# A change to a kernel

A Trainium2 kernel in Tile. Each change is traced through the code before it is run; then its result is given, and at the end why.

## The inputs

From the reference program:

~~~python
D_MODEL = 1024
BATCH = 1
SEQ = 512
DEPTH = 1
MIX_WIDTH = D_MODEL
GLA_HEADS = 4
GLA_DV = MIX_WIDTH // 2 // GLA_HEADS
GLA_DK = GLA_DV // 2
GLA_GATE_RANK = 16
GLA_GATE_NORM = 16.0
GLA_CHUNK = 64
SWA_HEAD_DIM = 64
SWA_Q_HEADS = MIX_WIDTH // 2 // SWA_HEAD_DIM
SWA_KV_HEADS = 2
SWA_BLOCK = 128
SWA_WINDOW = 128
REL_BUCKETS = 32
REL_MAX_DIST = 128
D_FF = 4 * D_MODEL
NORM_EPS = 1e-6
COL_SIZES = (
    GLA_HEADS * GLA_DK,
    GLA_HEADS * GLA_DK,
    GLA_HEADS * GLA_DV,
    GLA_HEADS * GLA_DV,
    2 * GLA_GATE_RANK,
    SWA_Q_HEADS * SWA_HEAD_DIM,
    SWA_KV_HEADS * SWA_HEAD_DIM,
    SWA_KV_HEADS * SWA_HEAD_DIM,
)
IN_COLS = int(sum(COL_SIZES))
SPLITS = [int(s) for s in np.cumsum(COL_SIZES)[:-1]]
DEPTH_2 = 2
HEAD_DIM = 64
Q_HEADS = 8
KV_HEADS = 2
GROUP = Q_HEADS // KV_HEADS
ATTN_WIDTH = Q_HEADS * HEAD_DIM
KV_WIDTH = KV_HEADS * HEAD_DIM
WINDOW = 128
BLOCK = 128
POOL_WIDTH = D_MODEL - ATTN_WIDTH
POOL_WINDOWS = (2, 4, 8, 16)
CONV_K = 31
def setup_inputs(seed=0):
    out = dict(first_inputs(seed))
    for name, value in second_inputs(seed + 1).items():
        if name != "x":
            out[name + "_2"] = value
    return out
def setup_inputs(seed=0):
    import zlib
    import numpy as np
    out = dict(_drawn_inputs(seed))
    spreads = {}
    factors = {'gla_norm': 2.888,
     'swa_sink': 64.0,
     'norm_mix_post': 2.937,
     'norm_mlp_pre': 10.244,
     'norm_mlp_post': 13.203,
     'a_sinks_2': 24.874,
     'c_dw_b_2': 15.511,
     'c_ln_b_2': 48.02,
     'pre_norm_2': 2.671,
     'post_norm_2': 11.351,
     'b_pool_scale_2': 3.141,
     'c_ln_g_2': 18.327}
    for name, (base, spread) in spreads.items():
        noise = np.random.default_rng([zlib.crc32(name.encode()), seed]).standard_normal(out[name].shape)
        drawn = base * np.exp(spread * noise) if base else spread * noise
        out[name] = __import__('jax').numpy.asarray(drawn.astype(out[name].dtype))
    for name, factor in factors.items():
        out[name] = (out[name] * factor).astype(out[name].dtype)
    return out
~~~

## The kernel

This version passes the check below. Parts that the changes do not touch are left out, as marked.

~~~python
from contextlib import ExitStack
import concourse.bass as bass
import concourse.tile as tile
from concourse import mybir
from concourse._compat import with_exitstack
F32 = mybir.dt.float32
F32R = mybir.dt.float32r
U32 = mybir.dt.uint32
AF = mybir.ActivationFunctionType
ALU = mybir.AluOpType
AX = mybir.AxisListType
PSUM = bass.MemoryType.PSUM
DRAM = bass.MemoryType.DRAM
T = 512
D = 1024
EPS = 1e-6
PARTS = ((0, 256), (256, 256))
POOL_CONV = (0, 3)
C_IDENT, C_MF, C_MB, C_EDGE, C_SCAN = 0, 128, 256, 384, 448
C_CONST = 960
C_ALIBI = 2048
PSUM_BANKS = {"acc": 2, "s": 2, "tp": 2, "o": 1, "m": 1}
class Net:
    def __init__(self, ctx, tc):
        self.tc, self.nc = tc, tc.nc
        p = lambda name, bufs, **kw: ctx.enter_context(tc.tile_pool(name=name, bufs=bufs, **kw))
        self.const = p("const", 1)
        self.big = p("big", 13)
        self.wp = p("wp", 3)
        self.whp = p("whp", 4)
        self.tp = p("tp", 17)
        self.small = p("small", 4)
        self.dram = p("dram", 1, space=DRAM)
        self.psp = {t: p("ps_" + t, n, space=PSUM) for t, n in PSUM_BANKS.items()}
    def b8(self, dt=F32, name="b8"):
        return self.big.tile([128, 4, T], dt, tag="b8", name=name)
    def t2(self, shape=(128, T), dt=F32, name="t2"):
        return self.tp.tile(list(shape), dt, tag="t2", name=name)
    def ps(self, tag, shape=(128, T), name=None):
        return self.psp[tag].tile(list(shape), F32, tag=tag, name=name or "ps_" + tag)
    def xbuf(self):
        return Act([self.b8(F32R, "xh0"), self.b8(F32R, "xh1")], [self.b8(F32R, "xl0"), self.b8(F32R, "xl1")])
    def split_into(self, hi, lo, src):
        nc = self.nc
        nc.scalar.activation(out=hi, in_=src, func=AF.Copy)
        nc.vector.tensor_tensor(out=lo, in0=src, in1=hi.bitcast(F32), op=ALU.subtract)
    def unit(self, loads, width=256, paired=False):
        nc = self.nc
        with self.tc.high_priority():
            raw = self.wp.tile([128, 4, width], F32, tag="w", name="w")
            for dst, src in loads(raw):
                nc.sync.dma_start(out=dst, in_=src)
            hi = self.whp.tile([128, 4, width], F32R, tag="wh", name="wh")
            lo = self.whp.tile([128, 4, width], F32R, tag="wl", name="wl")
            if paired:
                split = lambda t, f: [t.rearrange(f, v=2, j=2)[:, :, :, i, :] for i in range(2)]
                rv = split(raw, "p k (v j d) -> p k v j d")
                hv, lv = (split(t, "p k (j v d) -> p k v j d") for t in (hi, lo))
            else:
                rv, hv, lv = [raw], [hi], [lo]
            for r, h, l in zip(rv, hv, lv):
                nc.scalar.activation(out=h, in_=r, func=AF.Copy)
                nc.vector.tensor_tensor(out=l, in0=r, in1=h.bitcast(F32), op=ALU.subtract)
        return hi, lo
    def slab(self, w, c0, r0=0, width=256, rows="n", cols="n"):
        us = []
        for kh in range(2):
            a = r0 + kh * 512
            def loads(raw, kh=kh, a=a):
                if rows == f"m{kh}":
                    for kv in range(2):
                        yield raw[kv * 64:(kv + 1) * 64], w[
                            a + kv * 256:a + (kv + 1) * 256, c0:c0 + width
                        ].rearrange("(j d) c -> d j c", d=64)
                elif cols == "p":
                    for kv in range(2):
                        yield raw[:, :, kv * 128:(kv + 1) * 128], w[
                            a:a + 512, c0 + kv * 256:c0 + kv * 256 + 128
                        ].rearrange("(k p) c -> p k c", p=128)
                else:
                    yield raw, w[a:a + 512, c0:c0 + width].rearrange("(k p) c -> p k c", p=128)
            us.append(self.unit(loads, width, cols == "p"))
        return us
    def fm(self, us, i, x, t0=0, nt=T, width=128):
        nc = self.nc
        ps = self.ps("acc", [width, nt])
        n = 0
        for k in range(8):
            hi, lo = us[k // 4]
            xh, xl = x.hi(k, t0, nt), x.lo(k, t0, nt)
            for a, b in ((hi, xh), (hi, xl), (lo, xh)):
                nc.tensor.matmul(out=ps, lhsT=a[:, k % 4, i * width:(i + 1) * width], rhs=b, start=n == 0, stop=n == 23)
                n += 1
        return ps
    def tm(self, us, x, tb, width=256):
        nc = self.nc
        ps = self.ps("acc", [128, width])
        n = 0
        for k in range(8):
            hi, lo = us[k // 4]
            xh, xl = x.hi(k, tb * 128, 128), x.lo(k, tb * 128, 128)
            for a, b in ((xh, hi), (xh, lo), (xl, hi)):
                nc.tensor.matmul(out=ps, lhsT=a, rhs=b[:, k % 4, :], start=n == 0, stop=n == 23)
                n += 1
        return ps
class Act:
    def __init__(self, h, l):
        self.h, self.l = h, l
    def hi(self, k, t0=0, nt=T):
        return self.h[k // 4][:, k % 4, t0:t0 + nt]
    def lo(self, k, t0=0, nt=T):
        return self.l[k // 4][:, k % 4, t0:t0 + nt]
class Norm:
    def __init__(self, net, eng=None):
        self.net, self.acc, self.seen = net, net.t2(name="nacc"), set()
        self.eng = eng or net.nc.vector
    def add(self, src, t0, nt):
        net, nc = self.net, self.net.nc
        acc = self.acc[:, t0:t0 + nt]
        first = [p for p in PARTS if t0 <= p[0] < t0 + nt and p not in self.seen]
        self.seen.update(first)
        if first:
            nc.scalar.activation(out=acc, in_=src, func=AF.Square)
        else:
            sq = net.t2([128, nt], name="sq")
            nc.scalar.activation(out=sq, in_=src, func=AF.Square)
            self.eng.tensor_tensor(out=acc, in0=acc, in1=sq, op=ALU.add)
    def finish(self, t0, nt):
        st = colsum(self.net, self.acc[:, t0:t0 + nt], nt)
        return spread(self.net, rsqrt_cols(self.net, st, nt // 128, 1.0 / D), nt)
def colsum(net, src, nt):
    nc = net.nc
    n = nt // 128
    st = net.ps("m", [128, n], name="st")
    for i in range(n):
        nc.tensor.matmul(out=st[:, i:i + 1], lhsT=src[:, i * 128:(i + 1) * 128], rhs=net.ones[:, 0:1],
                         start=True, stop=True)
    return st
def rsqrt_cols(net, src, n, scale):
    nc = net.nc
    r = net.small.tile([128, n], F32, tag=f"r{n}", name="r")
    nc.scalar.activation(out=r, in_=src, func=AF.Sqrt, scale=scale, bias=net.eps[:, 0:1])
    nc.vector.reciprocal(out=r, in_=r)
    return r
def spread(net, r, nt):
    nc = net.nc
    rb = net.ps("tp", [128, nt], name="rb")
    for i in range(nt // 128):
        nc.tensor.matmul(out=rb[:, i * 128:(i + 1) * 128], lhsT=r[:, i:i + 1].to_broadcast([128, 128]),
                         rhs=net.ident, start=True, stop=True)
    return rb
def attention(net, q, kt, v, bias, sink, nsink, span, done):
    nc = net.nc
    def scores(n, kv):
# ... lines 155 to 158 left out
        nm, den, es = (net.small.tile([128, 4], F32, tag=t, name=t) for t in ("nm", "den", "es"))
# ... lines 160 to 174 left out
        return ls, den, es, kb0, w
    def sums(n, kv, o, st):
        ls, den, es, kb0, w = st
        r = slice(kv * 64, kv * 64 + 64)
# ... lines 179 to 194 left out
    st = scores(*units[0])
    yield
    o = None
    for i, (n, kv) in enumerate(units):
# ... lines 199 to 205 left out
        yield
        st = nxt
def weave(main, side, per):
    due = 0.0
    for step in main:
        step()
        due += per
        while due >= 1.0:
            next(side, None)
            due -= 1.0
    for _ in side:
        pass
@with_exitstack
def net_kernel(ctx: ExitStack, tc: tile.TileContext, a, consts, onehot, out):
    nc = tc.nc
    net = Net(ctx, tc)
    const, small = net.const, net.small
    sync, pool = nc.sync, nc.gpsimd
    al = slice(0, 128)
    cs = const.tile([128, C_CONST], F32, name="cs")
    x_t = [net.b8(name="x_t"), net.b8(name="x_t")]
    x_d = a["x"][0]
    xv = [x_t[tb // 2].rearrange("p a t -> p (a t)")[:, (tb % 2) * D:(tb % 2 + 1) * D] for tb in range(4)]
    names = [("norm_mix_pre", a["norm_mix_pre"][0:1, :]), ("norm_mix_post", a["norm_mix_post"][0:1, :]),
# ... lines 230 to 232 left out
             ("ln_g", a["c_ln_g_2"][0:1, :]), ("ln_b", a["c_ln_b_2"][0:1, :])]
    rows0 = net.t2([8, 128], name="rows0")
    nc.scalar.dma_start(out=cs[:, C_IDENT:C_IDENT + 128], in_=consts[:, C_IDENT:C_IDENT + 128])
    nc.scalar.dma_start(out=rows0, in_=names[0][1].rearrange("o (k p) -> (o k) p", p=128))
    for tb in range(4):
        sync.dma_start(out=xv[tb], in_=x_d[tb * 128:(tb + 1) * 128, :])
    net.ident = cs[:, C_IDENT:C_IDENT + 128]
# ... lines 240 to 243 left out
    net.ones = const.tile([128, 2], F32, name="ones")
    nc.vector.memset(net.ones, 1.0)
    net.eps = const.tile([128, 1], F32, name="eps")
    nc.vector.memset(net.eps, EPS)
    vec = const.tile([128, 96], F32, name="vec")
# ... lines 249 to 255 left out
    ss = const.tile([128, 4], F32, name="ss")
    X = net.xbuf()
    xp = [net.ps(t, name="xT") for t in ("acc", "acc", "s", "s", "tp", "tp", "o", "m")]
    for tb in range(4):
# ... lines 260 to 262 left out
        gk = g("norm_mix_pre", k)
# ... lines 264 to 266 left out
    for tb in range(4):
        sq = net.big.tile([128, D], F32, tag="b8", name="sqx")
        nc.scalar.activation(out=sq, in_=xv[tb], func=AF.Square, accum_out=ss[:, tb:tb + 1])
    r0 = const.tile([128, 4], F32, name="r0")
# ... lines 271 to 274 left out
    nc.scalar.activation(out=rb, in_=rbp, func=AF.Copy)
    w_in = a["w_in"][0]
    us_kv = net.slab(w_in, 2080)
    rows = net.t2([88, 128], name="rows")
    pool.dma_start(out=cs[:, 128:C_CONST], in_=consts[:, 128:C_CONST])
    for i, (nm, ap) in enumerate(names[1:]):
# ... lines 281 to 287 left out
    rel = const.tile([33, 8], F32, name="rel")
# ... lines 289 to 294 left out
    line = net.t2([8, 512], name="line")
    nc.vector.tensor_copy(out=line, in_=lps)
    line_d = net.dram.tile([8, 512], F32, name="line_d")
    pool.dma_start(out=line_d, in_=line)
    bias_t = const.tile([128, 8 * 384], F32, name="bias_t")
    bias = [bias_t[:, kv * 1536:(kv + 1) * 1536].rearrange("p (j s) -> p j s", j=4) for kv in range(2)]
# ... lines 301 to 303 left out
    def sinks(ap, nm):
        s = const.tile([128, 8], F32, name=nm)
        pool.dma_start(out=s, in_=ap.to_broadcast([128, 8]))
        ns = const.tile([128, 8], F32, name=nm + "n")
        nc.vector.tensor_scalar(out=ns, in0=s, scalar1=-1.0, scalar2=None, op0=ALU.mult)
        return s, ns
    sink1, nsink1 = sinks(a["swa_sink"][0:1, :], "sk1")
    gnorm = const.tile([128, 128], F32, name="gnorm")
    pool.dma_start(out=gnorm, in_=a["gla_norm"][0:1, :].to_broadcast([128, 128]))
    taps = const.tile([128, 8, 32], F32, name="taps")
# ... lines 314 to 316 left out
    pool.dma_start(out=wg[16:32, :, 64:128], in_=a["w_gate_up_bwd"][0].rearrange("r (h d) -> r h d", h=4))
    def scaled(dst, ps, t0=0, nt=T, scale=None, mul=None):
        m = (mul if mul is not None else rb)[:, t0:t0 + nt]
        if scale is None:
            nc.vector.tensor_tensor(out=dst, in0=ps, in1=m, op=ALU.mult)
        else:
            nc.vector.scalar_tensor_tensor(out=dst, in0=ps, scalar=scale, in1=m, op0=ALU.mult, op1=ALU.mult)
    def v_tok(vt):
        vps = net.ps("tp", [128, 4, 128], name="vps")
        for tb in range(4):
            nc.tensor.transpose(vps[:, tb, :], vt[:, tb * 128:(tb + 1) * 128], net.ident)
        v = net.t2([128, 4, 128], name="vs")
        nc.scalar.activation(out=v, in_=vps, func=AF.Copy)
        return v
# ... lines 331 to 336 left out
        us = net.slab(w_in, 1568 + sl * 128, cols="p")
# ... lines 338 to 342 left out
    M = net.xbuf()
    def done1(n, o):
        tt = slice(n * 128, n * 128 + 128)
        o = o[:, :, ::-1]
        nc.scalar.activation(out=M.h[1][:, :, tt], in_=o, func=AF.Copy)
        nc.vector.tensor_tensor(out=M.l[1][:, :, tt], in0=o, in1=M.h[1][:, :, tt].bitcast(F32), op=ALU.subtract)
    q_g, k_g, b_g = net.b8(name="q_g"), net.b8(name="k_g"), net.b8(name="b_g")
    dec = const.tile([128, 4, 8], F32, name="dec")
    def gates():
        zu = []
        with tc.high_priority():
            zraw = net.wp.tile([128, 8, 32], F32, tag="w", name="zraw")
            sync.dma_start(out=zraw, in_=w_in[:, 1536:1568].rearrange("(k p) c -> p k c", p=128))
            zh = net.whp.tile([128, 8, 32], F32R, tag="wh", name="zh")
            zl = net.whp.tile([128, 8, 32], F32R, tag="wl", name="zl")
            net.split_into(zh, zl, zraw)
        zu = [(zh[:, 0:4], zl[:, 0:4]), (zh[:, 4:8], zl[:, 4:8])]
        z = net.t2([32, T], name="z")
        nc.vector.tensor_tensor(out=z, in0=net.fm(zu, 0, X, width=32), in1=rb[0:32, :], op=ALU.mult)
        es = []
        for h in range(4):
            gp = net.ps("m", name="gp")
            nc.tensor.matmul(out=gp, lhsT=wg[:, h, :], rhs=z, start=True, stop=True)
            e = net.t2(name="e")
            nc.scalar.activation(out=e, in_=gp, func=AF.Abs, bias=gateb(h))
            nc.vector.tensor_scalar(out=b_g[:, h, :], in0=gp, scalar1=gateb(h), scalar2=0.0, op0=ALU.add, op1=ALU.min)
            es.append(e)
        for e in es:
            nc.scalar.activation(out=e, in_=e, func=AF.Exp, scale=-1.0)
        for e in es:
            nc.scalar.activation(out=e, in_=e, func=AF.Ln, bias=1.0)
        for h in range(4):
            b = b_g[:, h, :]
            nc.vector.tensor_tensor(out=es[h], in0=b, in1=es[h], op=ALU.subtract)
            for rr, st_ in ((slice(0, 64), 1), (slice(64, 128), -1)):
                nc.vector.tensor_tensor_scan(out=b[rr, ::st_], data0=scan_m[rr], data1=es[h][rr, ::st_], initial=0.0,
                                             op0=ALU.mult, op1=ALU.add)
    def qk(c0, dst, scale):
        us = []
        def block(j):
            if not us:
                us.extend(net.slab(w_in, c0))
            ps = net.fm(us, j, X)
            t = net.t2(name="qk")
            scaled(t, ps, scale=scale)
            for i in range(2):
                for o in range(2):
                    nc.scalar.activation(out=dst[o * 64:o * 64 + 64, 2 * j + i, :], in_=t[i * 64:i * 64 + 64, :],
                                         func=AF.Copy)
# ... lines 392 to 394 left out
    va = net.b8(name="va")
    ga = net.b8(name="ga")
    o_g = net.b8(name="o_g")
    oss = const.tile([128, 16], F32, name="oss")
    am = [net.t2([128, 4, 128], name=f"am{d}") for d in range(2)]
    Sh = [net.t2([128, 4, 128], name=f"S{i}") for i in range(2)]
    S = lambda rr, c: Sh[c // 4][rr, c % 4, :]
    for t in am + Sh:
        pool.memset(t, 0.0)
    chunks = lambda t: t.rearrange("p (c t) -> p c t", c=8)
    def gla():
        hs = {}
        def decays(h):
# ... lines 408 to 470 left out
        for h in range(4):
# ... lines 472 to 477 left out
            yield
    def tok(c0, dst, eng):
        us = []
        def block(tb):
            if not us:
                us.extend(net.slab(w_in, c0))
            ps = net.tm(us, X, tb)
            nc.scalar.activation(out=dst(tb), in_=ps, func=AF.Copy, scale=r0[:, tb:tb + 1])
        return [lambda tb=tb: block(tb) for tb in range(4)]
    cols = lambda t, i: lambda tb: t[:, tb, i * 256:(i + 1) * 256]
    side = gla()
    for step in tok(512, cols(va, 0), 0):
        step()
    weave(tok(768, cols(va, 1), 0) + tok(1024, cols(ga, 0), 0) + tok(1280, cols(ga, 1), 0), side, 1.1)
    for tb in range(4):
# ... lines 493 to 499 left out
        for tb in range(4):
# ... lines 501 to 505 left out
    H = [net.b8(name="h"), net.b8(name="h")]
    class Post:
        def __init__(self, gpost, gpre, resid=None, scaled=False):
            self.gpost, self.gpre, self.resid, self.scaled = gpost, gpre, resid, scaled
            self.y = [net.b8(name="y"), net.b8(name="y")]
            self.norm = self.n2 = self.X = self.rb = None
        def yb(self, k, t0, nt):
            return self.y[k // 4][:, k % 4, t0:t0 + nt]
        def sq(self, src, t0, nt):
            if self.norm is None:
                self.norm = Norm(net)
            self.norm.add(src, t0, nt)
        def take(self, k, ps, t0, nt):
            nc.scalar.activation(out=self.yb(k, t0, nt), in_=ps, func=AF.Copy)
            self.sq(ps, t0, nt)
        def finish(self, t0, nt):
            if self.X is None:
                self.X = net.xbuf()
                self.n2 = Norm(net)
                if not self.scaled:
                    self.rb = net.t2(name="rbs")
            rb = self.norm.finish(t0, nt)
            X = self.X
            for k in range(8):
                y, h = self.yb(k, t0, nt), H[k // 4][:, k % 4, t0:t0 + nt]
                gk = g(self.gpre, k)
                nc.vector.scalar_tensor_tensor(out=y, in0=y, scalar=g(self.gpost, k), in1=rb, op0=ALU.mult, op1=ALU.mult)
                if self.resid:
                    nc.vector.tensor_tensor(out=h, in0=y, in1=self.resid(k, t0, nt), op=ALU.add)
                else:
                    pool.tensor_tensor(out=h, in0=y, in1=h, op=ALU.add)
                if not self.scaled:
                    hi = X.hi(k, t0, nt)
                    nc.scalar.activation(out=hi, in_=h, func=AF.Copy, scale=gk)
                    nc.vector.scalar_tensor_tensor(out=X.lo(k, t0, nt), in0=h, scalar=gk, in1=hi.bitcast(F32),
                                                   op0=ALU.mult, op1=ALU.subtract)
                self.n2.add(h, t0, nt)
            rb2 = self.n2.finish(t0, nt)
            if not self.scaled:
                nc.scalar.activation(out=self.rb[:, t0:t0 + nt], in_=rb2, func=AF.Copy)
                return
            for k in range(8):
                u = net.t2([128, nt], name="u")
                nc.vector.scalar_tensor_tensor(out=u, in0=H[k // 4][:, k % 4, t0:t0 + nt], scalar=g(self.gpre, k),
                                               in1=rb2, op0=ALU.mult, op1=ALU.mult)
                net.split_into(X.hi(k, t0, nt), X.lo(k, t0, nt), u)
    def out_gemm(slabs, x, post, order):
        us = {}
        left = {p: 8 for p in PARTS}
        for k, part in order:
            if k // 2 not in us:
                us[k // 2] = slabs(k // 2)
            t0, nt = part or (0, T)
            post.take(k, net.fm(us[k // 2], k % 2, x, t0, nt), t0, nt)
            for p in [part] if part else PARTS:
                left[p] -= 1
                if not left[p]:
                    post.finish(*p)
    A, B = PARTS
    LATE = [(k, None) for k in range(4)] + [(k, p) for p in PARTS for k in range(4, 8)]
    BOTH = [(k, p) for h in range(2) for p in PARTS for k in range(h * 4, h * 4 + 4)]
    def blocks(slab_of, order, x, sink, split):
        us = {}
        def get(s):
            if s not in us:
                us[s] = slab_of(s)
            return us[s]
        for t0, nt in PARTS:
            for s, i, tag in order[:split]:
                sink(tag, net.fm(get(s), i, x, t0, nt), t0, nt)
        for s, i, tag in order[split:]:
            sink(tag, net.fm(get(s), i, x), 0, T)
    def resid0(k, t0, nt):
        nb = nt // 128
        xk = net.t2([128, nb, 128], name="xk")
        sync.dma_start(out=xk, in_=x_d[t0:t0 + nt, k * 128:(k + 1) * 128].rearrange("(b p) c -> p b c", p=128))
        ps = net.ps("s", [128, nt], name="xT2")
        for i in range(nb):
            nc.tensor.transpose(ps[:, i * 128:(i + 1) * 128], xk[:, i, :], net.ident)
        return ps
    w_out = a["w_out"][0]
    post = Post("norm_mix_post", "norm_mlp_pre", resid0)
    out_gemm(lambda s: net.slab(w_out, s * 256, rows="m1"), M, post, BOTH)
    X, rb = post.X, post.rb
    w_up, w_down = a["w_up"][0], a["w_down"][0]
    post = Post("norm_mlp_post", "pre0")
    for gi in range(4):
        F = net.xbuf()
        def relu2(k, ps, t0, nt):
            v_ = net.t2([128, nt], name="v_")
            nc.vector.scalar_tensor_tensor(out=v_, in0=ps, scalar=0.0, in1=rb[:, t0:t0 + nt], op0=ALU.max, op1=ALU.mult)
            nc.scalar.activation(out=F.hi(k, t0, nt), in_=v_, func=AF.Square)
            pool.tensor_tensor(out=v_, in0=v_, in1=v_, op=ALU.mult)
            nc.vector.tensor_tensor(out=F.lo(k, t0, nt), in0=v_, in1=F.hi(k, t0, nt).bitcast(F32), op=ALU.subtract)
# ... lines 600 to 613 left out
            def take(k, ps, t0, nt):
                y = post.yb(k, t0, nt)
                nc.vector.tensor_tensor(out=y, in0=y, in1=ps, op=ALU.add)
                post.sq(y, t0, nt)
            post.take = take
            out_gemm(lambda s: net.slab(w_down, s * 256, r0=gi * 1024), F, post, LATE)
    X, rb = post.X, post.rb
# ... lines 621 to 629 left out
    def put_a(tag, ps, t0, nt):
        if tag[0] == "g":
            sg = sga[:, tag[1], t0:t0 + nt]
            scaled(sg, ps, t0, nt)
            nc.scalar.activation(out=sg, in_=sg, func=AF.Silu)
        elif tag[0] == "q":
            scaled(q[:, tag[1], t0:t0 + nt], ps, t0, nt, scale=0.125)
        else:
            scaled({"k": kt, "v": vt}[tag[0]][:, t0:t0 + nt], ps, t0, nt)
    def slab_a(s):
        return net.slab(wa, (768, 896, 512, 0, 128)[s], cols="n" if s == 2 else "p")
# ... lines 641 to 645 left out
    M = net.xbuf()
    def done2(n, o):
        tt = slice(n * 128, n * 128 + 128)
        y = net.t2([128, 4, 128], name="ya")
        nc.vector.tensor_tensor(out=y, in0=o, in1=sga[:, :, tt], op=ALU.mult)
        nc.scalar.activation(out=M.h[0][:, :, tt], in_=y, func=AF.Copy)
        nc.vector.tensor_tensor(out=M.l[0][:, :, tt], in0=y, in1=M.h[0][:, :, tt].bitcast(F32), op=ALU.subtract)
# ... lines 653 to 659 left out
        for lv in range(gq + 1):
# ... lines 661 to 667 left out
    def gb_block(us, gq):
        if not us:
            us.extend(net.slab(wa, 1792 + (gq // 2) * 256))
        scaled(sgb[:, gq, :], net.fm(us, gq % 2, X))
# ... lines 672 to 684 left out
    wo = a["ab_w_out_2"][0]
    post = Post("post0", "pre1", scaled=True)
    out_gemm(lambda s: net.slab(wo, s * 256, rows="m0"), M, post, LATE)
    X = post.X
    wc = a["c_w_in_2"][0]
    for hf in range(2):
        tr = net.t2([31, T], name="taps_r")
# ... lines 692 to 696 left out
    cf = [net.b8(name="cf"), net.b8(name="cf")]
    gl = [net.b8(name="gl"), net.b8(name="gl")]
    blk = lambda t, k: t[k // 4][:, k % 4, :]
    def conv(k):
        gk, ck = blk(gl, k), blk(cf, k)
        tap = lambda s: taps[:, k, 30 - s:31 - s]
        if k in POOL_CONV:
            nc.scalar.activation(out=ck, in_=gk, func=AF.Identity, scale=tap(0), bias=g("dw_b", k))
            for s in range(1, 31):
                pr = net.t2(name="pr")
                nc.scalar.activation(out=pr[:, s:T], in_=gk[:, 0:T - s], func=AF.Copy, scale=tap(s))
                pool.tensor_tensor(out=ck[:, s:T], in0=ck[:, s:T], in1=pr[:, s:T], op=ALU.add)
            return
        cp = net.ps("s", name="cp")
        nc.vector.tensor_scalar(out=cp, in0=gk, scalar1=tap(0), scalar2=g("dw_b", k), op0=ALU.mult, op1=ALU.add)
        for s in range(1, 31):
            nc.vector.scalar_tensor_tensor(out=cp[:, s:T], in0=gk[:, 0:T - s], scalar=tap(s), in1=cp[:, s:T],
                                           op0=ALU.mult, op1=ALU.add)
        nc.scalar.activation(out=ck, in_=cp, func=AF.Copy)
    for kp in range(4):
        usa = net.slab(wc, kp * 256)
        usb = net.slab(wc, 1024 + kp * 256)
        for i in range(2):
            k = kp * 2 + i
            pb = net.fm(usb, i, X)
            pa = net.fm(usa, i, X)
            with tc.high_priority():
                nc.scalar.activation(out=blk(gl, k), in_=pb, func=AF.Sigmoid)
                nc.vector.tensor_tensor(out=blk(gl, k), in0=pa, in1=blk(gl, k), op=ALU.mult)
            conv(k)
    sgt = [net.b8(name="sgt"), net.b8(name="sgt")]
    for s in range(4):
        us = net.slab(wc, 2048 + s * 256)
        for i in range(2):
            k = s * 2 + i
            ps = net.fm(us, i, X)
            with tc.high_priority():
                nc.scalar.activation(out=blk(sgt, k), in_=ps, func=AF.Silu)
    asum = net.t2(name="asum")
    nc.vector.tensor_tensor(out=asum, in0=blk(cf, 0), in1=blk(cf, 1), op=ALU.add)
    for k in range(2, 8):
        nc.vector.tensor_tensor(out=asum, in0=asum, in1=blk(cf, k), op=ALU.add)
    st = colsum(net, asum, T)
    mu = small.tile([128, 4], F32, tag="mu", name="mu")
    nc.vector.tensor_scalar(out=mu, in0=st, scalar1=1.0 / D, scalar2=None, op0=ALU.mult)
    mub = spread(net, mu, T)
    nv = Norm(net)
    for k in range(8):
        ck = blk(cf, k)
        nc.vector.tensor_tensor(out=ck, in0=ck, in1=mub, op=ALU.subtract)
        nv.add(ck, 0, T)
    rbv = nv.finish(0, T)
    Y = net.xbuf()
    for k in range(8):
        ck = blk(cf, k)
        nc.vector.scalar_tensor_tensor(out=ck, in0=ck, scalar=g("ln_g", k), in1=rbv, op0=ALU.mult, op1=ALU.mult)
        nc.scalar.activation(out=ck, in_=ck, func=AF.Silu, bias=g("ln_b", k))
        nc.vector.tensor_tensor(out=ck, in0=ck, in1=blk(sgt, k), op=ALU.mult)
        net.split_into(Y.hi(k), Y.lo(k), ck)
    gpost = net.big.tile([128, D], F32, tag="b8", name="gpost")
    sync.dma_start(out=gpost, in_=a["post_norm_2"][1:2, :].to_broadcast([128, D]))
    wl = a["c_w_out_2"][0]
    yt = [net.b8(name="yt"), net.b8(name="yt")]
    ytv = lambda tb: yt[tb // 2].rearrange("p a t -> p (a t)")[:, (tb % 2) * D:(tb % 2 + 1) * D]
    ssq = const.tile([128, 4, 4], F32, name="ssq")
    def part_o(us, s, tb):
        ps = net.tm(us, Y, tb)
        nc.vector.tensor_copy(out=ytv(tb)[:, s * 256:(s + 1) * 256], in_=ps)
        sq = net.t2([128, 256], name="sq")
        nc.scalar.activation(out=sq, in_=ps, func=AF.Square, accum_out=ssq[:, tb, s:s + 1])
    for s in range(3):
        us = net.slab(wl, s * 256)
        for tb in range(4):
            part_o(us, s, tb)
    us = net.slab(wl, 768)
    for tb in range(4):
        hT = [net.ps(t, name="hT") for t in ("s", "tp")]
# ... lines 774 to 776 left out
        part_o(us, 3, tb)
        st = small.tile([128, 1], F32, tag="st1", name="st1")
        nc.vector.tensor_reduce(out=st, in_=ssq[:, tb, :], axis=AX.X, op=ALU.add)
        r = rsqrt_cols(net, st, 1, 1.0 / D)
        for hf in range(2):
            yv = ytv(tb)[:, hf * T:(hf + 1) * T]
            nc.vector.scalar_tensor_tensor(out=yv, in0=yv, scalar=r[:, 0:1], in1=gpost[:, hf * T:(hf + 1) * T],
# ... lines 784 to 786 left out
_INS = [
# ... lines 788 to 798 left out
    same = (p[:, None] // 64) == (p[None, :] // 64)
# ... lines 800 to 811 left out
    nb, me = 16, 8
# ... lines 813 to 821 left out
def kernel(**inputs):
# ... lines 823 to 829 left out
    def put(name, arr):
        arr = _np.ascontiguousarray(arr)
        arrays[f"in_{name}_dram"] = arr
        return nc.dram_tensor(f"in_{name}_dram", arr.shape, _mybir.dt.from_np(arr.dtype), kind="ExternalInput").ap()
# ... lines 834 to 836 left out
    consts, onehot = put("shape_constants", c), put("shape_onehot", oh)
    out = nc.dram_tensor("out_0_dram", (1, T, D), _mybir.dt.float32, kind="ExternalOutput").ap()
# ... lines 839 to 843 left out
~~~

## The check

Each version is built for the chip and then run in the instruction-level simulator with its race detector on. The run must end, and the outputs must be finite and agree with the reference within bounds. A version can fail by a data race, a semaphore race, a deadlock, NaN or inf, wrong values, a read of memory that it has not written, or a refusal by the build. The simulator fills memory that was never written with NaN and refuses most reads of bytes that still belong to an earlier tile. Tile gives a tile its slot at its first write; tiles of one tag take their slots in the order in which the code first writes them, while other ready work may be reordered; a deadlock over slots is found when the kernel is built.

## Change 1, to the kernel above

~~~diff
--- before.py
+++ after.py
@@ -1,4 +1,4 @@
-from contextlib import ExitStack
+from contextlib import ExitStack, nullcontext
 import concourse.bass as bass
 import concourse.tile as tile
 from concourse import mybir
@@ -15,7 +15,8 @@
 D = 1024
 EPS = 1e-6
 PARTS = ((0, 256), (256, 256))
-POOL_CONV = (0, 3)
+POOL_CONV = (0, 2, 4)
+PRIO = 1000
 C_IDENT, C_MF, C_MB, C_EDGE, C_SCAN = 0, 128, 256, 384, 448
 C_CONST = 960
 C_ALIBI = 2048
@@ -29,6 +30,7 @@
         self.wp = p("wp", 3)
         self.whp = p("whp", 4)
         self.tp = p("tp", 17)
+        self.sqp = p("sqp", 2)
         self.small = p("small", 4)
         self.dram = p("dram", 1, space=DRAM)
         self.psp = {t: p("ps_" + t, n, space=PSUM) for t, n in PSUM_BANKS.items()}
@@ -44,25 +46,30 @@
         nc = self.nc
         nc.scalar.activation(out=hi, in_=src, func=AF.Copy)
         nc.vector.tensor_tensor(out=lo, in0=src, in1=hi.bitcast(F32), op=ALU.subtract)
-    def unit(self, loads, width=256, paired=False):
+    def unit(self, loads, width=256, paired=False, dst=None, lo_eng=None, prio=PRIO):
         nc = self.nc
-        with self.tc.high_priority():
+        ctx = self.tc.high_priority(prio) if prio else nullcontext()
+        with ctx:
             raw = self.wp.tile([128, 4, width], F32, tag="w", name="w")
-            for dst, src in loads(raw):
-                nc.sync.dma_start(out=dst, in_=src)
-            hi = self.whp.tile([128, 4, width], F32R, tag="wh", name="wh")
-            lo = self.whp.tile([128, 4, width], F32R, tag="wl", name="wl")
-            if paired:
-                split = lambda t, f: [t.rearrange(f, v=2, j=2)[:, :, :, i, :] for i in range(2)]
-                rv = split(raw, "p k (v j d) -> p k v j d")
-                hv, lv = (split(t, "p k (j v d) -> p k v j d") for t in (hi, lo))
-            else:
-                rv, hv, lv = [raw], [hi], [lo]
-            for r, h, l in zip(rv, hv, lv):
-                nc.scalar.activation(out=h, in_=r, func=AF.Copy)
-                nc.vector.tensor_tensor(out=l, in0=r, in1=h.bitcast(F32), op=ALU.subtract)
-        return hi, lo
-    def slab(self, w, c0, r0=0, width=256, rows="n", cols="n"):
+            for d, src in loads(raw):
+                nc.sync.dma_start(out=d, in_=src)
+            if dst is None:
+                dst = [(self.whp.tile([128, 4, width], F32R, tag="wh", name="wh"),
+                        self.whp.tile([128, 4, width], F32R, tag="wl", name="wl"))]
+            n = 4 // len(dst)
+            for d, (hi, lo) in enumerate(dst):
+                rw = raw[:, d * n:(d + 1) * n]
+                if paired:
+                    split = lambda t, f: [t.rearrange(f, v=2, j=2)[:, :, :, i, :] for i in range(2)]
+                    rv = split(rw, "p k (v j d) -> p k v j d")
+                    hv, lv = (split(t, "p k (j v d) -> p k v j d") for t in (hi, lo))
+                else:
+                    rv, hv, lv = [rw], [hi], [lo]
+                for r, h, l in zip(rv, hv, lv):
+                    nc.scalar.activation(out=h, in_=r, func=AF.Copy)
+                    (lo_eng or nc.vector).tensor_tensor(out=l, in0=r, in1=h.bitcast(F32), op=ALU.subtract)
+        return [(hi[:, k, :], lo[:, k, :]) for hi, lo in dst for k in range(n)]
+    def slab(self, w, c0, r0=0, width=256, rows="n", cols="n", dst=(None, None), lo_eng=(None, None), prio=PRIO):
         us = []
         for kh in range(2):
             a = r0 + kh * 512
@@ -79,28 +86,26 @@
                         ].rearrange("(k p) c -> p k c", p=128)
                 else:
                     yield raw, w[a:a + 512, c0:c0 + width].rearrange("(k p) c -> p k c", p=128)
-            us.append(self.unit(loads, width, cols == "p"))
+            us += self.unit(loads, width, cols == "p", dst[kh], lo_eng[kh], prio)
         return us
     def fm(self, us, i, x, t0=0, nt=T, width=128):
         nc = self.nc
         ps = self.ps("acc", [width, nt])
         n = 0
-        for k in range(8):
-            hi, lo = us[k // 4]
+        for k, (hi, lo) in enumerate(us):
             xh, xl = x.hi(k, t0, nt), x.lo(k, t0, nt)
             for a, b in ((hi, xh), (hi, xl), (lo, xh)):
-                nc.tensor.matmul(out=ps, lhsT=a[:, k % 4, i * width:(i + 1) * width], rhs=b, start=n == 0, stop=n == 23)
+                nc.tensor.matmul(out=ps, lhsT=a[:, i * width:(i + 1) * width], rhs=b, start=n == 0, stop=n == 23)
                 n += 1
         return ps
     def tm(self, us, x, tb, width=256):
         nc = self.nc
         ps = self.ps("acc", [128, width])
         n = 0
-        for k in range(8):
-            hi, lo = us[k // 4]
+        for k, (hi, lo) in enumerate(us):
             xh, xl = x.hi(k, tb * 128, 128), x.lo(k, tb * 128, 128)
             for a, b in ((xh, hi), (xh, lo), (xl, hi)):
-                nc.tensor.matmul(out=ps, lhsT=a, rhs=b[:, k % 4, :], start=n == 0, stop=n == 23)
+                nc.tensor.matmul(out=ps, lhsT=a, rhs=b, start=n == 0, stop=n == 23)
                 n += 1
         return ps
 class Act:
@@ -122,7 +127,7 @@
         if first:
             nc.scalar.activation(out=acc, in_=src, func=AF.Square)
         else:
-            sq = net.t2([128, nt], name="sq")
+            sq = net.sqp.tile([128, nt], F32, tag="sq", name="sq")
             nc.scalar.activation(out=sq, in_=src, func=AF.Square)
             self.eng.tensor_tensor(out=acc, in0=acc, in1=sq, op=ALU.add)
     def finish(self, t0, nt):
@@ -205,6 +210,20 @@
             done(n, o.rearrange("p (j q) -> p j q", j=4))
         yield
         st = nxt
+class Side:
+    def __init__(self):
+        self.q = []
+    def add(self, gen):
+        self.q.append(gen)
+    def step(self, n=1):
+        while n > 0 and self.q:
+            try:
+                next(self.q[0])
+                n -= 1
+            except StopIteration:
+                self.q.pop(0)
+    def drain(self):
+        self.step(1 << 30)
 def weave(main, side, per):
     due = 0.0
     for step in main:
@@ -232,8 +251,8 @@
              ("post0", a["post_norm_2"][0:1, :]), ("dw_b", a["c_dw_b_2"][0:1, :]),
              ("ln_g", a["c_ln_g_2"][0:1, :]), ("ln_b", a["c_ln_b_2"][0:1, :])]
     rows0 = net.t2([8, 128], name="rows0")
-    nc.scalar.dma_start(out=cs[:, C_IDENT:C_IDENT + 128], in_=consts[:, C_IDENT:C_IDENT + 128])
-    nc.scalar.dma_start(out=rows0, in_=names[0][1].rearrange("o (k p) -> (o k) p", p=128))
+    sync.dma_start(out=cs[:, C_IDENT:C_IDENT + 128], in_=consts[:, C_IDENT:C_IDENT + 128])
+    sync.dma_start(out=rows0, in_=names[0][1].rearrange("o (k p) -> (o k) p", p=128))
     for tb in range(4):
         sync.dma_start(out=xv[tb], in_=x_d[tb * 128:(tb + 1) * 128, :])
     net.ident = cs[:, C_IDENT:C_IDENT + 128]
@@ -274,7 +293,7 @@
     rb = net.t2(name="rb0")
     nc.scalar.activation(out=rb, in_=rbp, func=AF.Copy)
     w_in = a["w_in"][0]
-    us_kv = net.slab(w_in, 2080)
+    us_kv = net.slab(w_in, 2080, prio=0)
     rows = net.t2([88, 128], name="rows")
     pool.dma_start(out=cs[:, 128:C_CONST], in_=consts[:, 128:C_CONST])
     for i, (nm, ap) in enumerate(names[1:]):
@@ -349,14 +368,13 @@
     q_g, k_g, b_g = net.b8(name="q_g"), net.b8(name="k_g"), net.b8(name="b_g")
     dec = const.tile([128, 4, 8], F32, name="dec")
     def gates():
-        zu = []
-        with tc.high_priority():
+        with tc.high_priority(PRIO):
             zraw = net.wp.tile([128, 8, 32], F32, tag="w", name="zraw")
             sync.dma_start(out=zraw, in_=w_in[:, 1536:1568].rearrange("(k p) c -> p k c", p=128))
             zh = net.whp.tile([128, 8, 32], F32R, tag="wh", name="zh")
             zl = net.whp.tile([128, 8, 32], F32R, tag="wl", name="zl")
             net.split_into(zh, zl, zraw)
-        zu = [(zh[:, 0:4], zl[:, 0:4]), (zh[:, 4:8], zl[:, 4:8])]
+        zu = [(zh[:, k, :], zl[:, k, :]) for k in range(8)]
         z = net.t2([32, T], name="z")
         nc.vector.tensor_tensor(out=z, in0=net.fm(zu, 0, X, width=32), in1=rb[0:32, :], op=ALU.mult)
         es = []
@@ -485,10 +503,10 @@
             nc.scalar.activation(out=dst(tb), in_=ps, func=AF.Copy, scale=r0[:, tb:tb + 1])
         return [lambda tb=tb: block(tb) for tb in range(4)]
     cols = lambda t, i: lambda tb: t[:, tb, i * 256:(i + 1) * 256]
-    side = gla()
+    gla_side = gla()
     for step in tok(512, cols(va, 0), 0):
         step()
-    weave(tok(768, cols(va, 1), 0) + tok(1024, cols(ga, 0), 0) + tok(1280, cols(ga, 1), 0), side, 1.1)
+    weave(tok(768, cols(va, 1), 0) + tok(1024, cols(ga, 0), 0) + tok(1280, cols(ga, 1), 0), gla_side, 1.1)
     for tb in range(4):
         gt = ga[:, tb, :]
         nc.scalar.activation(out=gt, in_=gt, func=AF.Silu)
@@ -505,8 +523,8 @@
         net.split_into(M.hi(h), M.lo(h), tp)
     H = [net.b8(name="h"), net.b8(name="h")]
     class Post:
-        def __init__(self, gpost, gpre, resid=None, scaled=False):
-            self.gpost, self.gpre, self.resid, self.scaled = gpost, gpre, resid, scaled
+        def __init__(self, gpost, gpre, scaled=False):
+            self.gpost, self.gpre, self.scaled = gpost, gpre, scaled
             self.y = [net.b8(name="y"), net.b8(name="y")]
             self.norm = self.n2 = self.X = self.rb = None
         def yb(self, k, t0, nt):
@@ -526,30 +544,32 @@
                     self.rb = net.t2(name="rbs")
             rb = self.norm.finish(t0, nt)
             X = self.X
+            yield
             for k in range(8):
                 y, h = self.yb(k, t0, nt), H[k // 4][:, k % 4, t0:t0 + nt]
                 gk = g(self.gpre, k)
                 nc.vector.scalar_tensor_tensor(out=y, in0=y, scalar=g(self.gpost, k), in1=rb, op0=ALU.mult, op1=ALU.mult)
-                if self.resid:
-                    nc.vector.tensor_tensor(out=h, in0=y, in1=self.resid(k, t0, nt), op=ALU.add)
-                else:
-                    pool.tensor_tensor(out=h, in0=y, in1=h, op=ALU.add)
+                pool.tensor_tensor(out=h, in0=y, in1=h, op=ALU.add)
                 if not self.scaled:
                     hi = X.hi(k, t0, nt)
                     nc.scalar.activation(out=hi, in_=h, func=AF.Copy, scale=gk)
                     nc.vector.scalar_tensor_tensor(out=X.lo(k, t0, nt), in0=h, scalar=gk, in1=hi.bitcast(F32),
                                                    op0=ALU.mult, op1=ALU.subtract)
                 self.n2.add(h, t0, nt)
+                yield
             rb2 = self.n2.finish(t0, nt)
             if not self.scaled:
                 nc.scalar.activation(out=self.rb[:, t0:t0 + nt], in_=rb2, func=AF.Copy)
                 return
+            yield
             for k in range(8):
                 u = net.t2([128, nt], name="u")
                 nc.vector.scalar_tensor_tensor(out=u, in0=H[k // 4][:, k % 4, t0:t0 + nt], scalar=g(self.gpre, k),
                                                in1=rb2, op0=ALU.mult, op1=ALU.mult)
                 net.split_into(X.hi(k, t0, nt), X.lo(k, t0, nt), u)
-    def out_gemm(slabs, x, post, order):
+                yield
+    side = Side()
+    def out_gemm(slabs, x, post, order, per=3):
         us = {}
         left = {p: 8 for p in PARTS}
         for k, part in order:
@@ -560,31 +580,38 @@
             for p in [part] if part else PARTS:
                 left[p] -= 1
                 if not left[p]:
-                    post.finish(*p)
+                    side.drain()
+                    side.add(post.finish(*p))
+                    side.step()
+            side.step(per)
     A, B = PARTS
     LATE = [(k, None) for k in range(4)] + [(k, p) for p in PARTS for k in range(4, 8)]
     BOTH = [(k, p) for h in range(2) for p in PARTS for k in range(h * 4, h * 4 + 4)]
-    def blocks(slab_of, order, x, sink, split):
+    def blocks(slab_of, order, x, sink, split, per=3):
         us = {}
         def get(s):
             if s not in us:
                 us[s] = slab_of(s)
             return us[s]
-        for t0, nt in PARTS:
+        for t0, nt in PARTS if split else ():
             for s, i, tag in order[:split]:
                 sink(tag, net.fm(get(s), i, x, t0, nt), t0, nt)
+                side.step(per)
+            side.drain()
         for s, i, tag in order[split:]:
             sink(tag, net.fm(get(s), i, x), 0, T)
-    def resid0(k, t0, nt):
-        nb = nt // 128
-        xk = net.t2([128, nb, 128], name="xk")
-        sync.dma_start(out=xk, in_=x_d[t0:t0 + nt, k * 128:(k + 1) * 128].rearrange("(b p) c -> p b c", p=128))
-        ps = net.ps("s", [128, nt], name="xT2")
-        for i in range(nb):
-            nc.tensor.transpose(ps[:, i * 128:(i + 1) * 128], xk[:, i, :], net.ident)
-        return ps
+    def residual():
+        for k in range(8):
+            xk = net.t2([128, 4, 128], name="xk")
+            sync.dma_start(out=xk, in_=x_d[:, k * 128:(k + 1) * 128].rearrange("(b p) c -> p b c", p=128))
+            ps = net.ps("s", name="xT2")
+            for tb in range(4):
+                nc.tensor.transpose(ps[:, tb * 128:(tb + 1) * 128], xk[:, tb, :], net.ident)
+            nc.scalar.activation(out=H[k // 4][:, k % 4, :], in_=ps, func=AF.Copy)
+            yield
+    side.add(residual())
     w_out = a["w_out"][0]
-    post = Post("norm_mix_post", "norm_mlp_pre", resid0)
+    post = Post("norm_mix_post", "norm_mlp_pre")
     out_gemm(lambda s: net.slab(w_out, s * 256, rows="m1"), M, post, BOTH)
     X, rb = post.X, post.rb
     w_up, w_down = a["w_up"][0], a["w_down"][0]
@@ -684,9 +711,10 @@
         net.split_into(M.h[1][:, gq, :], M.l[1][:, gq, :], sg)
     wo = a["ab_w_out_2"][0]
     post = Post("post0", "pre1", scaled=True)
-    out_gemm(lambda s: net.slab(wo, s * 256, rows="m0"), M, post, LATE)
+    out_gemm(lambda s: net.slab(wo, s * 256, rows="m0"), M, post, LATE, 5)
     X = post.X
     wc = a["c_w_in_2"][0]
+    LO = [(None, pool)] * 12
     for hf in range(2):
         tr = net.t2([31, T], name="taps_r")
         sync.dma_start(out=tr, in_=a["c_dw_w_2"][0, :, 0, hf * T:(hf + 1) * T])
@@ -708,73 +736,100 @@
                 pool.tensor_tensor(out=ck[:, s:T], in0=ck[:, s:T], in1=pr[:, s:T], op=ALU.add)
             return
         cp = net.ps("s", name="cp")
-        nc.vector.tensor_scalar(out=cp, in0=gk, scalar1=tap(0), scalar2=g("dw_b", k), op0=ALU.mult, op1=ALU.add)
-        for s in range(1, 31):
+        nc.vector.tensor_scalar(out=cp[:, 1:T], in0=gk[:, 0:T - 1], scalar1=tap(1), scalar2=g("dw_b", k), op0=ALU.mult,
+                                op1=ALU.add)
+        nc.vector.tensor_copy(out=cp[:, 0:1], in_=g("dw_b", k))
+        for s in range(2, 31):
             nc.vector.scalar_tensor_tensor(out=cp[:, s:T], in0=gk[:, 0:T - s], scalar=tap(s), in1=cp[:, s:T],
                                            op0=ALU.mult, op1=ALU.add)
-        nc.scalar.activation(out=ck, in_=cp, func=AF.Copy)
+        nc.vector.scalar_tensor_tensor(out=ck, in0=gk, scalar=tap(0), in1=cp, op0=ALU.mult, op1=ALU.add)
+    mean_w = const.tile([128, 128], F32, name="mean_w")
+    nc.vector.memset(mean_w, 1.0 / D)
+    def glu(usa, usb, i, k, parts):
+        for t0, nt in parts:
+            dst = blk(gl, k)[:, t0:t0 + nt]
+            pb = net.fm(usb, i, X, t0, nt)
+            pa = net.fm(usa, i, X, t0, nt)
+            with tc.high_priority(PRIO):
+                nc.scalar.activation(out=dst, in_=pb, func=AF.Sigmoid)
+                nc.vector.tensor_tensor(out=dst, in0=pa, in1=dst, op=ALU.mult)
+            side.step(5)
+    mub = None
     for kp in range(4):
-        usa = net.slab(wc, kp * 256)
-        usb = net.slab(wc, 1024 + kp * 256)
+        usb = net.slab(wc, 1024 + kp * 256, lo_eng=LO[kp * 2])
+        usa = net.slab(wc, kp * 256, lo_eng=LO[kp * 2 + 1])
+        if kp == 0:
+            for p in PARTS:
+                for i in range(2):
+                    glu(usa, usb, i, i, [p])
+                side.drain()
         for i in range(2):
             k = kp * 2 + i
-            pb = net.fm(usb, i, X)
-            pa = net.fm(usa, i, X)
-            with tc.high_priority():
-                nc.scalar.activation(out=blk(gl, k), in_=pb, func=AF.Sigmoid)
-                nc.vector.tensor_tensor(out=blk(gl, k), in0=pa, in1=blk(gl, k), op=ALU.mult)
+            if kp:
+                glu(usa, usb, i, k, [(0, T)])
             conv(k)
     sgt = [net.b8(name="sgt"), net.b8(name="sgt")]
     for s in range(4):
-        us = net.slab(wc, 2048 + s * 256)
+        us = net.slab(wc, 2048 + s * 256, lo_eng=LO[8 + s])
         for i in range(2):
             k = s * 2 + i
             ps = net.fm(us, i, X)
-            with tc.high_priority():
+            with tc.high_priority(PRIO):
                 nc.scalar.activation(out=blk(sgt, k), in_=ps, func=AF.Silu)
-    asum = net.t2(name="asum")
-    nc.vector.tensor_tensor(out=asum, in0=blk(cf, 0), in1=blk(cf, 1), op=ALU.add)
-    for k in range(2, 8):
-        nc.vector.tensor_tensor(out=asum, in0=asum, in1=blk(cf, k), op=ALU.add)
-    st = colsum(net, asum, T)
-    mu = small.tile([128, 4], F32, tag="mu", name="mu")
-    nc.vector.tensor_scalar(out=mu, in0=st, scalar1=1.0 / D, scalar2=None, op0=ALU.mult)
-    mub = spread(net, mu, T)
-    nv = Norm(net)
-    for k in range(8):
-        ck = blk(cf, k)
-        nc.vector.tensor_tensor(out=ck, in0=ck, in1=mub, op=ALU.subtract)
-        nv.add(ck, 0, T)
-    rbv = nv.finish(0, T)
-    Y = net.xbuf()
-    for k in range(8):
-        ck = blk(cf, k)
-        nc.vector.scalar_tensor_tensor(out=ck, in0=ck, scalar=g("ln_g", k), in1=rbv, op0=ALU.mult, op1=ALU.mult)
-        nc.scalar.activation(out=ck, in_=ck, func=AF.Silu, bias=g("ln_b", k))
-        nc.vector.tensor_tensor(out=ck, in0=ck, in1=blk(sgt, k), op=ALU.mult)
-        net.split_into(Y.hi(k), Y.lo(k), ck)
+    wl = a["c_w_out_2"][0]
+    ws = []
+    for s in range(4):
+        if s < 2:
+            dst = (None, None)
+        elif s == 2:
+            hl = [net.big.tile([128, 8, 256], F32R, tag="b8", name="w8") for _ in range(2)]
+            dst = [[(hl[0][:, kh * 4:kh * 4 + 4], hl[1][:, kh * 4:kh * 4 + 4])] for kh in range(2)]
+        else:
+            dst = [[tuple(net.t2([128, 2, 256], F32R, name="w2") for _ in range(2)) for _ in range(2)] for _ in range(2)]
+        ws.append(net.slab(wl, s * 256, dst=dst, prio=0))
     gpost = net.big.tile([128, D], F32, tag="b8", name="gpost")
     sync.dma_start(out=gpost, in_=a["post_norm_2"][1:2, :].to_broadcast([128, D]))
-    wl = a["c_w_out_2"][0]
+    mub = net.ps("m", name="mub")
+    order = [k for k in range(8) if k not in POOL_CONV] + list(POOL_CONV)
+    for n, k in enumerate(range(8)):
+        nc.tensor.matmul(out=mub, lhsT=mean_w, rhs=blk(cf, k), start=n == 0, stop=n == 7)
+    Y = net.xbuf()
+    nv = Norm(net, pool)
+    def layer_norm(t0, nt):
+        tt = slice(t0, t0 + nt)
+        for k in range(8):
+            ck = blk(cf, k)[:, tt]
+            nc.vector.tensor_tensor(out=ck, in0=ck, in1=mub[:, tt], op=ALU.subtract)
+            nv.add(ck, t0, nt)
+            yield
+        rbv = nv.finish(t0, nt)
+        yield
+        for k in range(8):
+            ck = blk(cf, k)[:, tt]
+            nc.vector.scalar_tensor_tensor(out=ck, in0=ck, scalar=g("ln_g", k), in1=rbv, op0=ALU.mult, op1=ALU.mult)
+            nc.scalar.activation(out=ck, in_=ck, func=AF.Silu, bias=g("ln_b", k))
+            pool.tensor_tensor(out=ck, in0=ck, in1=blk(sgt, k)[:, tt], op=ALU.mult)
+            net.split_into(Y.hi(k, t0, nt), Y.lo(k, t0, nt), ck)
+            yield
     yt = [net.b8(name="yt"), net.b8(name="yt")]
     ytv = lambda tb: yt[tb // 2].rearrange("p a t -> p (a t)")[:, (tb % 2) * D:(tb % 2 + 1) * D]
     ssq = const.tile([128, 4, 4], F32, name="ssq")
-    def part_o(us, s, tb):
-        ps = net.tm(us, Y, tb)
-        nc.vector.tensor_copy(out=ytv(tb)[:, s * 256:(s + 1) * 256], in_=ps)
-        sq = net.t2([128, 256], name="sq")
-        nc.scalar.activation(out=sq, in_=ps, func=AF.Square, accum_out=ssq[:, tb, s:s + 1])
-    for s in range(3):
-        us = net.slab(wl, s * 256)
-        for tb in range(4):
-            part_o(us, s, tb)
-    us = net.slab(wl, 768)
+    side.add(layer_norm(*PARTS[0]))
+    side.drain()
+    side.add(layer_norm(*PARTS[1]))
     for tb in range(4):
+        if tb == 2:
+            side.drain()
+        for s in range(4):
+            ps = net.tm(ws[s], Y, tb)
+            nc.vector.tensor_copy(out=ytv(tb)[:, s * 256:(s + 1) * 256], in_=ps)
+            sq = net.sqp.tile([128, 256], F32, tag="sq", name="sq")
+            nc.scalar.activation(out=sq, in_=ps, func=AF.Square, accum_out=ssq[:, tb, s:s + 1])
+            side.step(3)
         hT = [net.ps(t, name="hT") for t in ("s", "tp")]
         for k in range(8):
             nc.tensor.transpose(hT[k // 4][:, (k % 4) * 128:(k % 4 + 1) * 128],
                                 H[k // 4][:, k % 4, tb * 128:(tb + 1) * 128], net.ident)
-        part_o(us, 3, tb)
         st = small.tile([128, 1], F32, tag="st1", name="st1")
         nc.vector.tensor_reduce(out=st, in_=ssq[:, tb, :], axis=AX.X, op=ALU.add)
         r = rsqrt_cols(net, st, 1, 1.0 / D)
~~~

### Trace

1. Inventory, in diff order.
 - Constants: `POOL_CONV` becomes (0, 2, 4) and `PRIO = 1000` is new.
 - New pool `sqp`: 2 slots, tag "sq", at most 2048 bytes each.
 - `unit`/`slab`: optional `dst`, `lo_eng`, `prio`; they return 8 per-k pairs. `fm`/`tm` index these.
 - `Norm.add` takes its square from `sqp`, not "t2".
 - `Side` queue added. The two first DMAs move to sync. `gates` builds 8 pairs.
 - `Post` loses `resid`, and `finish` becomes a generator. `residual` writes H through PSUM "s".
 - `conv` changes its tap order. `mean_w` is added. `glu` runs by halves for kp == 0. Pool makes some lo halves.
 - Tail: `wl` is prefetched for all four slabs. "b8" gets two `w8` tiles and "t2" eight `w2` tiles. `mub` is a PSUM "m" tile. `layer_norm` is a generator by halves, and the last loop runs tb outermost.

2. Weight indexing. With `dst` None, `n = 4 // 1 = 4`, so one unit gives 4 pairs and a slab 8; `enumerate(us)` gives k 0..7, so n reaches 23 at the last matmul. With the `w2` list, `len(dst)` is 2 and n = 2: raw[:, 0:2] and raw[:, 2:4] each go to a [128,2,256] tile, again 4 pairs. For `w8`, hl[0][:, 0:4] and then 4:8 are filled. The `paired` rearrangement keeps its shape because rw has 4 k rows. Indices agree.

3. SBUF space, in bytes. b8 is 13·8192 = 106496; w is 3·4096 = 12288; wh and wl are 2·4·4096 = 32768; t2 is 17·2048 = 34816; sq is 4096. Together 190464. Printed constants: cs 3840, bias_t 12288, taps 1024, gnorm 512, mean_w 512, vec 384, and about 544 of small tiles padded to 32 bytes. That is 19104. The small pool is about 1 KiB. The sum is about 210600 against about 208 KiB. It is close, and parts of gla are left out, so an overflow cannot be shown from the printed lines.

4. Is H written before it is read? `side.add(residual())` is queued before the first `out_gemm`. With BOTH and per=3, the 8 residual steps are spent by the third item, and `side.drain()` precedes the first `post.finish`. `pool.tensor_tensor(out=h, in0=y, in1=h...)` has all operands in SBUF. H is present in full.

5. Are `post.X` and `post.rb` set when taken? `side.add(...)` then `side.step()` runs finish to its first yield, after X is made. For the first half everything is drained before the second finish is queued. Later `blocks` reads part A first, with `side.drain()` after that pass, and the first step of the second finish has already begun. Part A of X is therefore written in code before its reads. For the scaled post, the kp == 0 branch reads PARTS[0] first and drains before PARTS[1]. This ordering holds.

6. Conv. Columns 1..511 get tap(1)·gk shifted plus the bias, column 0 gets the bias, s runs 2..30, and the end adds tap(0)·gk. One PSUM input per DVE instruction; the writes are 4-byte. GpSimd touches only SBUF in `lo_eng` and in the pool multiply. Values and operands stand.

7. PSUM tag "m" has one slot. `mub` holds it. `nv.finish` for part 0 calls `colsum`, which takes `net.ps("m", ...)`. What frees `mub`? Its last readers are the part 1 subtractions, `in1=mub[:, tt]`, coded after that colsum. Those subtractions need only cf and mub, no new slot, and touch columns 256..511. Ready work may be reordered, so they can run ahead and free the bank. This is a narrow dependence on reordering, but not by itself a proven cycle.

8. Tag "b8" in the tail, 13 slots, in first-write order. After the sgt stage, X (4) and gl (2) are past their last readers. Remaining or newly written, in code order:
 - H, 2 tiles, read by the transposes in every tb up to 3;
 - cf, 2 tiles, read and rewritten by both halves of `layer_norm`;
 - sgt, 2 tiles, read by both halves in `in1=blk(sgt, k)[:, tt]`;
 - w8, 2 tiles, read by `net.tm(ws[2], Y, tb)` up to tb = 3;
 - gpost, 1 tile, read at the end of each tb;
 - Y, 4 tiles, read by every `tm` up to tb = 3.
 The sum is 13. `yt[0]` is the fourteenth and `yt[1]` the fifteenth. In the earlier version there was no w8, and the normalisation of all 512 columns ended in code before the first yt write, so cf and sgt could go.

9. Can any of the 13 be freed before yt[0] is written at tb = 0, s = 0 by `nc.vector.tensor_copy(out=ytv(tb)...)`? H, w8, gpost and Y each have readers in tb = 3, whose transposes or matmuls follow through the "acc", "s" and "tp" slots and the output built from yt. Only cf and sgt remain: cf[0] and sgt[0] are finished after the second phase of `layer_norm(*PARTS[1])`, k = 3. That phase needs rbv, hence `nv.finish`, hence all eight `nv.add` calls of part 1.

10. Can those eight adds run without yt[0]? Code order with `side.step(3)`:
 - s = 0: acc tile 1, copy to yt[0] (blocked), sq tile, then k = 0, 1, 2;
 - s = 1: acc tile 2, copy to yt[0] (blocked), sq tile, then k = 3, 4, 5;
 - s = 2: acc tile 3, sq tile, then k = 6, 7 and finish.
 "acc" has 2 banks. Tiles 1 and 2 stay held because their copies to yt[0] have not run. Tile 3 gets no bank, so its matmul does not run, and neither does the Square that first writes the sq tile of s = 2.

11. Does k = 6 need a slot behind that sq tile? k = 0 of part 1 is the `first` case and writes acc directly; k = 6 takes `net.sqp.tile(... tag="sq")`, the same tag as the s = 2 square. Tiles of a tag are first written in code order, so k = 6 waits for the square of s = 2. The chain closes: yt[0] waits for cf[0] or sgt[0]; these wait for rbv; rbv waits for k = 6; k = 6 waits for sq of s = 2; that waits for an acc bank; the bank waits for the copy into yt[0]. Reordering cannot break it, since every link is data or a slot.

12. Remaining places. Eight w2 tiles plus nacc and the few other live tiles stay inside 17 "t2" slots. The four prefetched slabs use 4 wh/wl slots for s = 0, 1, which are exactly full and have no later claimant. `order` is computed and unused, which is harmless because the mean sums all k.

13. Weighing. The slot cycle at tb = 0 is certain from the printed counts and is met when the kernel is built. The "m" bank dependence in step 7 would lead to the same class. The space sum is close but not shown to overflow. The forecast is a deadlock over slots.

Verdict before the run: it deadlocks (chance of passing: 6 in 100).

### Result

The version deadlocked.

~~~text
DeadlockException: Deadlock detected!
Tile hT_8963 (needed by I-8965, InstMatmult from kernel.py::831) is waiting for a slot of tag 's' of pool 'ps_s' (bufs=2); all of that tag's slots are held by hT_8672, hT_8830.
Tile yt_8424 (needed by I-8531, InstTensorCopy from kernel.py::825) is waiting for a slot of tag 'b8' of pool 'big' (bufs=13); all of that tag's slots are held by cf_6980, cf_6981, gpost_8408, h_1922, h_1923, sgt_8096, sgt_8097, w8_8378, w8_8379, xh0_8419, xh1_8420, xl0_8421, xl1_8422.
Tile ps_acc_8584 (needed by I-8585, InstMatmult from kernel.py::108) is waiting for a slot of tag 'acc' of pool 'ps_acc' (bufs=2); all of that tag's slots are held by ps_acc_8506, ps_acc_8544.
If the tiles on a line above must be live at the same time, raise bufs= for their tag or give some of them another tag.
  line 894, in kernel: with _tile.TileContext(nc, schedule_with_timeline_sim=True) as tc:
~~~

## Trying a fix

Steps 8 to 11 found this: yt_8424 is the fourteenth "b8" tile, the line's thirteen holders match step 8, and ps_acc_8584 is step 10's third acc tile behind ps_acc_8506 and ps_acc_8544. One "b8" slot must be freed; gpost_8408 half-fills its own and fits in "t2".

~~~diff
--- before.py
+++ after.py
@@ -788,6 +788,7 @@
             dst = [[tuple(net.t2([128, 2, 256], F32R, name="w2") for _ in range(2)) for _ in range(2)] for _ in range(2)]
         ws.append(net.slab(wl, s * 256, dst=dst, prio=0))
-    gpost = net.big.tile([128, D], F32, tag="b8", name="gpost")
-    sync.dma_start(out=gpost, in_=a["post_norm_2"][1:2, :].to_broadcast([128, D]))
+    gpost = [net.t2(name="gpost") for _ in range(2)]
+    for hf in range(2):
+        sync.dma_start(out=gpost[hf], in_=a["post_norm_2"][1:2, hf * T:(hf + 1) * T].to_broadcast([128, T]))
     mub = net.ps("m", name="mub")
     order = [k for k in range(8) if k not in POOL_CONV] + list(POOL_CONV)
@@ -836,5 +837,5 @@
         for hf in range(2):
             yv = ytv(tb)[:, hf * T:(hf + 1) * T]
-            nc.vector.scalar_tensor_tensor(out=yv, in0=yv, scalar=r[:, 0:1], in1=gpost[:, hf * T:(hf + 1) * T],
+            nc.vector.scalar_tensor_tensor(out=yv, in0=yv, scalar=r[:, 0:1], in1=gpost[hf],
                                            op0=ALU.mult, op1=ALU.mult)
             nc.vector.tensor_tensor(out=yv, in0=yv, in1=hT[hf], op=ALU.add)
~~~

Twelve "b8" tiles remain, so yt[0] takes the thirteenth slot; yt[1] is first written at tb = 2, after the drain, when cf and sgt can go. "t2" then holds eight w2, nacc and two gpost tiles, eleven of 17, and no pool grows. The risks are a left-out use of gpost, the near-full SBUF of step 3 and a fault that the deadlock hid. The count itself is firm. Chance of passing: 85 in 100.

The patched version passed the check.

The run confirms the move of gpost: the build orders everything, and the outputs agree. It does not prove the forecast's "eleven of 17" for "t2", since left-out lines may hold more such tiles; the patched version was not run on a chip. The patch cures the slot cycle by leaving one "b8" slot for yt[0]. It keeps the prefetch and the overlap of part 1, and gives up two "t2" slots and one undivided load.

## Why change 1 failed

Slots are given at first write, in code order within a tag, and a slot returns only after the last use of its tile; the check's rules for the build decide the case. A cycle of such waits cannot be ordered. Before the change, h, cf, sgt, Y, gpost and yt made exactly 13 "b8" tiles, so the output stage needed no release from the normalisation. The "sq" link comes from the code, since the message does not name it.

On a chip. The build stops while the instructions are being ordered, so no program exists and nothing reaches a chip.

The trace in hindsight. The forecast was right, and steps 8 to 11 decided it. The byte figures in step 3, of which the small tiles are estimates, do sum to about 210600, but that step rested partly on left-out allocations. The build of the patched version settles that space suffices. Step 7's doubt about the single "m" bank also stands in the patched version, so it was no fault; the message lists no wait on it.

To carry over. When a change prefetches tiles into a full tag and starts the output stage before the previous stage ends, count the tag's live tiles at the first output write. Then follow whether the releases need other slots, here "acc" and "sq", held behind that write.
